# A change to a kernel

A Trainium2 kernel in Tile. Each change is traced through the code before it is run; then its result is given, and at the end why.

## The inputs

From the reference program:

~~~python
D_MODEL = 1024
BATCH = 1
SEQ = 512
DEPTH = 2
MEM_LEN = 256
GRID_W = 64
CHUNK = 128
Q_BLOCK = 128
EPS = 1e-6
GM_GROUPS = 4
GM_GROUP_DIM = 128
GM_WIDTH = GM_GROUPS * GM_GROUP_DIM
HEAD_DIM = 64
N_Q_HEADS = 8
N_KV_HEADS = 2
Q_PER_KV = N_Q_HEADS // N_KV_HEADS
ATT_WIDTH = N_Q_HEADS * HEAD_DIM
KV_WIDTH = N_KV_HEADS * HEAD_DIM
ROPE_THETA = 10000.0
MIX_WIDTH = GM_WIDTH + ATT_WIDTH
IN_WIDTH = 2 * GM_WIDTH + ATT_WIDTH + 2 * KV_WIDTH
SPLITS = (GM_WIDTH, 2 * GM_WIDTH, 2 * GM_WIDTH + ATT_WIDTH, 2 * GM_WIDTH + ATT_WIDTH + KV_WIDTH)
X_HEADS = 4
X_HEAD_DIM = D_MODEL // X_HEADS
N_EXPERTS = 16
EC_FACTOR = 2
EXPERT_FF = 1024
kernel_name = 'hybrid_gmlp_gqa_ec_encoder'
_drawn_inputs = setup_inputs
def setup_inputs(seed: int = 0) -> dict:
    key = jax.random.key(seed)
    ks = jax.random.split(key, 24)
    def nrm(k, shape, scale):
        return jax.random.normal(k, shape, jnp.float32) * scale
    def gain(k, shape):
        return 1.0 + 0.05 * jax.random.normal(k, shape, jnp.float32)
    L, D = DEPTH, D_MODEL
    return {
        'x': nrm(ks[0], (BATCH, SEQ, D), 1.0),
        'mem': nrm(ks[1], (BATCH, MEM_LEN, D), 1.0),
        'mix_norm_g': gain(ks[2], (L, D)),
        'w_in': nrm(ks[3], (L, D, IN_WIDTH), D ** -0.5),
        'gm_v_norm_g': gain(ks[4], (L, GM_WIDTH)),
        'gm_w_s': nrm(ks[5], (L, GM_GROUPS, CHUNK, CHUNK), CHUNK ** -0.5),
        'gm_b_s': gain(ks[6], (L, GM_GROUPS, CHUNK)),
        'q_norm_g': gain(ks[7], (L, HEAD_DIM)),
        'k_norm_g': gain(ks[8], (L, HEAD_DIM)),
        'branch_norm_g': gain(ks[9], (L, 2, GM_WIDTH)),
        'w_out': nrm(ks[10], (L, MIX_WIDTH, D), MIX_WIDTH ** -0.5),
        'xattn_norm_g': gain(ks[11], (L, D)),
        'mem_norm_g': gain(ks[12], (D,)),
        'xattn_w_q': nrm(ks[13], (L, D, D), D ** -0.5),
        'xattn_w_kv': nrm(ks[14], (L, D, 2 * D), D ** -0.5),
        'xattn_w_o': nrm(ks[15], (L, D, D), D ** -0.5),
        'ffn_norm_g': gain(ks[16], (L, D)),
        'w_router': nrm(ks[17], (L, D, N_EXPERTS), D ** -0.5),
        'w_gate': nrm(ks[18], (L, N_EXPERTS, D, EXPERT_FF), D ** -0.5),
        'w_up': nrm(ks[19], (L, N_EXPERTS, D, EXPERT_FF), D ** -0.5),
        'w_down': nrm(ks[20], (L, N_EXPERTS, EXPERT_FF, D), EXPERT_FF ** -0.5),
        'final_norm_g': gain(ks[21], (D,)),
    }
def setup_inputs(seed=0):
    import zlib
    import numpy as np
    out = dict(_drawn_inputs(seed))
    spreads = {}
    factors = {'xattn_norm_g': 5.971, 'mem_norm_g': 5.861, 'ffn_norm_g': 2.703}
    for name, (base, spread) in spreads.items():
        noise = np.random.default_rng([zlib.crc32(name.encode()), seed]).standard_normal(out[name].shape)
        drawn = base * np.exp(spread * noise) if base else spread * noise
        out[name] = jnp.asarray(drawn.astype(out[name].dtype))
    for name, factor in factors.items():
        out[name] = (out[name] * factor).astype(out[name].dtype)
    return out
~~~

## The kernel

This version passes the check below. Parts that the changes do not touch are left out, as marked.

~~~python
import functools
import itertools
import math
from contextlib import ExitStack
import numpy as np
import concourse.bass as bass
import concourse.mybir as mybir
F32 = mybir.dt.float32
F32R = mybir.dt.float32r
I32 = mybir.dt.int32
BF16 = mybir.dt.bfloat16
AF = mybir.ActivationFunctionType
ALU = mybir.AluOpType
AX = mybir.AxisListType
PSUM = bass.MemoryType.PSUM
P = 128
D = 1024
S = 512
L = 2
M = 256
TT = S // P
KD = D // P
NE = 16
CAP = 64
FF = 1024
NH = 8
EPS = 1e-6
class Pieces:
    def __init__(self, t):
        self.t, self.i = t, 0
    def tile(self, shape, dt, name, tag):
        i, n = self.i, shape[1]
        self.i = (i + n) % self.t.shape[1]
        return self.t[:, i:i + n]
def build(tc, a, out):
# ... lines 36 to 38 left out
    def pool(stack, name, bufs=1, **kw):
        return stack.enter_context(tc.tile_pool(name=name, bufs=bufs, reuse_waits="tile", **kw))
    base = pool(es, "base")
    wk = pool(es, "wk", 2)
    RD, RM = 4, 15
    kvp = pool(es, "kvp", 2, side="right")
    KV_FROM = 3
    ring, spare, loads = [None], [False], [0]
    ps = ent(tc.tile_pool(name="ps", bufs=4, space=PSUM))
    def bank(tag):
        return ps.tile([P, 512], F32, name=tag, tag=tag, bufs=4 if tag == "acc" else 2)
    turn = [0]
    def bank2():
        turn[0] ^= 1
        return bank("ms"[turn[0]])
    def slot(shape, dt, nm):
        loads[0] += 1
        if spare[0] and loads[0] % 8 == 0:
            return kvp.tile(shape, dt, name=nm, tag="k")
        return ring[0].tile(shape, dt, name=nm, tag="w")
    def load(src, b, c):
        t = slot([P, b, c], F32, "w")
        nc.sync.dma_start(t, src)
        return t
    def split_ps(p, hi, lo, col=None):
        if col is None:
            first = nc.scalar.activation(hi, p, AF.Copy)
            nc.vector.tensor_tensor(lo, p, hi.bitcast(F32), op=ALU.subtract)
        else:
            first = nc.scalar.activation(hi, p, AF.Copy, scale=col)
            nc.vector.scalar_tensor_tensor(lo, p, col, hi.bitcast(F32), op0=ALU.mult, op1=ALU.subtract)
        return first
    def mm3(o, lh, ll, rh, rl, start, stop):
        nc.tensor.matmul(o, lh, rh, start=start, stop=False)
        nc.tensor.matmul(o, lh, rl, start=False, stop=False)
        nc.tensor.matmul(o, ll, rh, start=False, stop=stop)
    def sumsq(dst, src, n):
        j = wk.tile([P, 512], BF16, name="junk", bufs=1)
        return nc.scalar.activation(j[:, 0:n], src, AF.Square, accum_out=dst)
    def rstd_from(dst, ssq, n, more=None):
        sh = list(ssq.shape)
        w = max(math.prod(sh[1:]), TT)
        if len(sh) == 2:
            v, t = (wk.tile([P, w], F32, name=nm, tag=f"{nm}{w}")[:, 0:sh[1]] for nm in ("nv", "nt"))
        else:
            v, t = (wk.tile(sh, F32, name=nm, tag=f"{nm}{w}") for nm in ("nv", "nt"))
# ... lines 85 to 101 left out
    def warm(n, after):
        p = bank("acc")
        for _ in range(n):
            nosync(nc.tensor.matmul(p[:, 0:P], ident, ident, start=True, stop=True), after, "fills a wait")
    def x_stats():
        return (wk.tile([P, 2, TT], F32, name="ssq_x", tag="ssq_x"), wk.tile([P, TT], F32, name="r_x", tag="r_x"))
    def half_sumsq(ssq, t, half, src=None):
        return sumsq(ssq[:, half, t:t + 1], (x if src is None else src)[:, t, half * 512:(half + 1) * 512], 512)
    def tsl(t):
        return slice(t * P, (t + 1) * P)
    def nosync(after, before, why):
        tc.add_manual_dep(after.ins, before.ins.name,
                          mybir.DependencyInfo(mybir.DependencyClass.NoSync, mybir.DependencyReason.DATA), reason=why)
    WARM = (12, (2, 1, 1, 1, 1, 1, 1, 1), 4, 3)
    x = base.tile([P, TT, D], F32, name="x")
    xin = a["x"].rearrange("(t p) d -> p t d", p=P)
    nc.sync.dma_start(x[:, 0], xin[:, 0])
    ident = base.tile([P, P], F32, name="ident")
    nc.scalar.dma_start(ident, a["cst"][:, 0:P])
    cols = base.tile([P, 80], F32, name="cols")
    nc.scalar.dma_start(cols, a["cols"])
    rkc = base.tile([P, P + 1], F32, name="rkc")
    earlier, slots = rkc[:, 0:P], rkc[:, P:]
    wrt = base.tile([P, KD, L * NE], F32, name="wrt")
    sel = base.tile([P, L, NE], F32, name="sel")
    ones = base.tile([P, 1], F32, name="ones")
    nc.vector.memset(ones, 1.0)
    ones_b = base.tile([P, 64], BF16, name="ones_b")
    nc.vector.memset(ones_b, 1.0)
    C_MIX, C_XAT, C_FFN, C_BR, C_MEM, C_BS = 0, 16, 32, 48, 64, 72
    def col(base_, l, k):
        return cols[:, base_ + l * 8 + k:base_ + l * 8 + k + 1]
    def x_transposed(hs, t, halves=(0, 1), tag=None):
        for half in halves:
            p = bank(tag) if tag else bank2()
            for kk in range(4):
                k = half * 4 + kk
                nc.tensor.transpose(p[:, tsl(kk)], x[:, t, tsl(k)], ident)
            p3 = p.rearrange("p (k s) -> p k s", k=4)
            last = split_ps(p3, hs[half][0][:, :, tsl(t)], hs[half][1][:, :, tsl(t)])
        return last
    def aT_tiles(aTp):
        return [(aTp.tile([P, 4, S], F32R, name="ah", tag="aT"), aTp.tile([P, 4, S], F32R, name="al", tag="aT"))
                for _ in range(2)]
    def stream(wp, src, c0, width, gain=None):
        kp = 2048 // width
        n = 512 // width
        v = src.rearrange("(k p) c -> p k c", p=P)
        nk = v.shape[1]
        for k0 in range(0, nk, kp):
            wt = load(v[:, k0:k0 + kp, c0:c0 + width], kp, width)
            yield from split_w(wp, wt, k0, gain)
    def split_sb(src, hi, lo, eng):
        nc.scalar.activation(hi, src, AF.Copy)
        eng.tensor_tensor(lo, src, hi.bitcast(F32), op=ALU.subtract)
    def split_w(wp, wt, k0, gain=None, eng=None):
        kp, width = wt.shape[1], wt.shape[2]
        n = 512 // width
        for s0 in range(0, kp, n):
            hi = wp.tile([P, n, width], F32R, name="wh", tag="wh")
            lo = wp.tile([P, n, width], F32R, name="wl", tag="wl")
# ... lines 163 to 168 left out
            yield [(k0 + s0 + i, hi[:, i], lo[:, i]) for i in range(n)]
    def tok_group(wp, tag, aT, src, c0, width, evac, gain=None, post=None, mids=(), by=None, parts=None):
        mids = list(mids)
        banks = [bank(tag) if tag else bank2() for _ in range(TT)]
        nk = src.shape[0] // P
        def mm(part, t):
            for k, wh, wl in part:
                h, lo = aT[k // 4]
                mm3(banks[t][:, 0:width], h[:, k % 4, tsl(t)], lo[:, k % 4, tsl(t)], wh, wl, k == 0, k == nk - 1)
        held = []
        for part in parts or stream(wp, src, c0, width, gain):
            if post is not None and part[-1][0] >= nk - 2 * len(part):
                held += part
                if part[-1][0] < nk - 1:
                    continue
                part = held
                for t in range(TT + 1):
                    if t < TT:
                        mm(part, t)
                        evac(t, banks[t][:, 0:width])
                    if t > 0:
                        post(t - 1)
                return
            for one in part:
                for t in range(TT):
                    mm([one], t)
            if mids:
                for _ in range(-(-len(mids) // ((by or nk - 2) - part[-1][0]))):
                    mids.pop(0)()
        for t in range(TT):
            evac(t, banks[t][:, 0:width])
    mem_src = a["mem"].rearrange("(t p) d -> p t d", p=P)
    def kv_tiles():
        spare[0] = False
        return kvp.tile([P, KD, M], F32, name="KT", tag="k"), kvp.tile([P, 2, D], F32, name="V", tag="k")
    rm = base.tile([P, 2], F32, name="rm")
    def mem_transposed(mem, mTh, mTl, first):
        if first:
            ssm = wk.tile([P, 2, 2], F32, name="ssm")
# ... lines 208 to 221 left out
    def kv_stream(wp, l, q):
        return stream(wp, a["xattn_w_kv"][l], q * 512, 512)
    def k_group(wp, n, mTs, KT, parts):
        ac = [bank("acc") for _ in range(4)]
        for part in parts:
            for k, wh, wl in part:
                for c in range(4):
                    mm3(ac[c][:, 0:M], wh[:, tsl(c)], wl[:, tsl(c)], mTs[0][:, k], mTs[1][:, k], k == 0, k == KD - 1)
        for c in range(4):
            nc.scalar.copy(KT[:, n * 4 + c], ac[c][:, 0:M])
    def v_group(wp, n, mTs, V, parts):
        ac = [bank("acc") for _ in range(2)]
        for part in parts:
            for k, wh, wl in part:
                for c in range(2):
                    mm3(ac[c], mTs[0][:, k, tsl(c)], mTs[1][:, k, tsl(c)], wh, wl, k == 0, k == KD - 1)
        for c in range(2):
            nc.scalar.copy(V[:, c, n * 512:(n + 1) * 512], ac[c])
    class Final:
        def __init__(self):
            (a01, self.r), (b01, _) = x_stats(), x_stats()
            self.ssq = [a01[:, 0], a01[:, 1], b01[:, 0], b01[:, 1]]
            o = [slot([P, 2, D], F32, "o") for _ in range(2)]
            self.o = [o[t // 2][:, t % 2] for t in range(TT)]
        def load_gain(self):
            self.fg = slot([P, D], F32, "fg")
            nc.sync.dma_start(self.fg, a["fg"])
        def added(self, c0, cw, t):
            i = (0, 512, 768).index(c0)
            sumsq(self.ssq[i][:, t:t + 1], x[:, t, c0:c0 + cw], cw)
            if i == 2 and t in (0, TT - 1):
                self.scale(0 if t == 0 else 1, t + 1)
        def scale(self, t0, t1):
            if t0 == 0:
                for t in range(2):
# ... lines 257 to 268 left out
    for l in range(L):
# ... lines 270 to 277 left out
        at = pool(s1, f"at{l}")
        hT = aT_tiles(aTp)
        ssq, rx = x_stats()
# ... lines 281 to 293 left out
        rows = at.tile([P, 768], F32, name="rows")
        nc.sync.dma_start(rows, a["rows"][:, l])
        wsT = at.tile([P, 4, P], F32, name="wsT")
        nc.sync.dma_start(wsT, a["wsT"][:, l * 4:(l + 1) * 4])
        rp = at.tile([P, 2, 2, TT, 64], F32, name="rp")
# ... lines 299 to 307 left out
        qd = at.tile([P, TT, 8, 64], F32, name="qd", tag="qd")
        kd = at.tile([P, TT, 2, 64], F32, name="kd")
        vv = at.tile([P, TT, P], F32, name="vv")
        sq = wk.tile([P, TT, 10], F32, name="sq")
        def qk_in(src, dst, nh, i, t, ssq):
            r = rx[:, t:t + 1]
            s3 = src.rearrange("p (h d) -> p h d", h=nh)
            raw = at.tile([P, 8, 64], F32, name="raw", tag="rj", bufs=3)[:, 0:nh]
            nc.scalar.activation(raw, s3, AF.Copy, scale=r)
            j = at.tile([P, 8, 64], F32, name="rj", tag="rj", bufs=3)[:, 0:nh]
# ... lines 318 to 321 left out
            t1 = at.tile([P, 8, 64], F32, name="rt", tag="rj", bufs=3)[:, 0:nh]
# ... lines 323 to 329 left out
        def kv_evac(t, b):
            qk_in(b[:, 0:P], kd[:, t], 2, 1, t, sq[:, t, 8:10])
            nc.scalar.activation(vv[:, t], b[:, P:M], AF.Copy, scale=rx[:, t:t + 1])
        banks = [bank2() for _ in range(TT)]
        parts = [[], []]
        def kv_mm(half, t):
            if t == 0:
                for part in split_w(wp, kv_w[half], half * 4, gmix):
                    parts[half] += part
            for k, wh, wl in parts[half]:
                h, lo = hT[half]
                mm3(banks[t][:, 0:256], h[:, k % 4, tsl(t)], lo[:, k % 4, tsl(t)], wh, wl, k == 0, k == KD - 1)
# ... lines 342 to 347 left out
        for half, t in seq:
# ... lines 349 to 352 left out
        def pair_transposed(src, h):
            p = bank("m")
            for t in range(TT):
                nc.tensor.transpose(p[:, tsl(t)], src[:, t, h:h + 2].rearrange("p h d -> p (h d)"), ident)
            return p
        HALF = (slice(0, 64), slice(64, P))
        ks = []
        def k_scaled():
            rk = wk.tile([P, TT, 2], F32, name="rk")
            rstd_from(rk, sq[:, :, 8:10], 64)
            nc.vector.tensor_tensor(kd, kd, rk[:, :, :, None].broadcast_to([P, TT, 2, 64]), op=ALU.mult)
        kp = []
        def k_stack(i):
            if i == 0:
                kp.append(pair_transposed(kd, 0))
            p, own, other = kp[0], HALF[i], HALF[1 - i]
            kh = at.tile([P, S], F32R, name="kh", bufs=2)
            kl = at.tile([P, S], F32R, name="kl", bufs=2)
            split_ps(p[own], kh[own], kl[own])
            nc.scalar.activation(kh[other], p[own], AF.Copy)
            nc.vector.tensor_tensor(kl[other], p[own], kh[own].bitcast(F32), op=ALU.subtract)
            ks.append((kh, kl))
        def rest():
            pass
# ... lines 377 to 379 left out
        qsc = wk.tile([P, TT, 8], F32, name="qsc")
        rstd_from(qsc, sq[:, :, 0:8], 64)
        nqsc = wk.tile([P, TT, 8], F32, name="nqsc")
        nc.vector.tensor_scalar(nqsc, qsc, -0.125, None, op0=ALU.mult)
        nc.vector.tensor_scalar(qsc, qsc, 0.125, None, op0=ALU.mult)
        ath = atp.tile([P, 4, S], F32R, name="ath", tag="a2")
        atl = atp.tile([P, 4, S], F32R, name="atl", tag="a2")
        sqs = at.tile([P, S], F32, name="sqs")
        last_exp = [None]
        def q_stack(h):
            p = pair_transposed(qd, h)
            both = []
            for i in range(2):
                own, other = HALF[i], HALF[1 - i]
                qs = at.tile([P, S], F32R, name="qs", bufs=3)
                nc.scalar.activation(qs[own], p[own], AF.Copy)
                nc.vector.tensor_tensor(qs[other], p[own], qs[own].bitcast(F32), op=ALU.subtract)
                both.append(qs)
            return both
        def probs(h, qs, t):
# ... lines 400 to 403 left out
            m = wk.tile([P, 1], F32, name="m", bufs=4)
            nc.vector.tensor_reduce(m, s, axis=AX.X, op=ALU.max)
            nb = wk.tile([P, 1], F32, name="nb", bufs=4)
            nc.vector.tensor_tensor(nb, m, nqsc[:, t, h:h + 1], op=ALU.mult)
            pt = at.tile([P, S], F32, name="P", bufs=7)
            rs = wk.tile([P, 1], F32, name="rs", bufs=4)
            last_exp[0] = nc.scalar.activation(pt, s, AF.Exp, bias=nb, scale=qsc[:, t, h:h + 1], accum_out=rs)
            ri = wk.tile([P, 1], F32, name="ri", bufs=4)
# ... lines 412 to 414 left out
        def p_transposed(Ps, kt):
            p = bank("m")
            for t in range(TT):
                nc.tensor.transpose(p[:, tsl(t)], Ps[t][:, tsl(kt)], ident)
            o = at.tile([P, S], F32, name="PT", bufs=5)
            nc.scalar.copy(o, p)
            return o
        def pv_step(pv, hp, kt, pair):
            kvh = hp // 2
            for i in range(2):
                nc.tensor.matmul(pv[i * 64:(i + 1) * 64], vv[:, kt, kvh * 64:(kvh + 1) * 64], pair[i],
                                 start=kt == 0, stop=kt == TT - 1)
        def pv_out(pv, hp):
            if hp == 0:
                nc.scalar.activation(sqs, pv, AF.Square)
            else:
                sqt = at.tile([P, S], F32, name="sqt", tag="rj", bufs=3)
                nc.scalar.activation(sqt, pv, AF.Square)
                nc.gpsimd.tensor_tensor(sqs, sqs, sqt, op=ALU.add)
            split_ps(pv, ath[:, hp], atl[:, hp], col(C_BR, l, 4 + hp))
# ... lines 435 to 453 left out
        v = at.tile([P, TT, S], F32, name="v")
        u = at.tile([P, TT, S], F32, name="u", tag="qd")
        ssv = wk.tile([P, TT], F32, name="ssv")
        tok_group(wp, "acc", hT, w_in, 512, 512,
                  lambda t, b: nc.vector.tensor_scalar(v[:, t], b, rx[:, t:t + 1], None, op0=ALU.mult), gmix)
        def gelu(dst, src, **kw):
            g = nc.scalar.activation(dst, src, AF.Gelu_apprx_tanh, **kw)
            nosync(g, last_exp, "one table switch")
# ... lines 462 to 465 left out
        rv = wk.tile([P, TT], F32, name="rv")
# ... lines 467 to 470 left out
        r_at = wk.tile([P, TT], F32, name="r_at")
# ... lines 472 to 474 left out
        rstd_from(r_at, pss[:, 0:TT], 512)
        def out_proj(tag, pair, r0, n, r, **kw):
            def evac(t, b):
                xs_ = x[:, t, n * 512:(n + 1) * 512]
                nc.vector.scalar_tensor_tensor(xs_, b, r[:, t:t + 1], xs_, op0=ALU.mult, op1=ALU.add)
            tok_group(wp, tag, [pair], a["w_out"][l][r0:r0 + 512], n * 512, 512, evac, **kw)
        ssg = wk.tile([P, TT], F32, name="ssg")
        r_gm = wk.tile([P, TT], F32, name="r_gm")
        gmh = aTp.tile([P, 4, S], F32R, name="gmh", tag="aT")
        gml = aTp.tile([P, 4, S], F32R, name="gml", tag="aT")
# ... lines 485 to 496 left out
        for t in range(TT):
            sumsq(ssg[:, t:t + 1], u[:, t], 512)
        rstd_from(r_gm, ssg, 512)
        s1.close()
        out_proj("acc", (ath, atl), 512, 0, r_at)
        out_proj("acc", (ath, atl), 512, 1, r_at)
        if l == 0:
            mTs = [atp.tile([P, KD, M], F32R, name="mT", tag="a2") for _ in range(2)]
            mem_transposed(load(mem_src, 2, D), *mTs, first=True)
            KT, V = kv_tiles()
        out_proj("acc", (gmh, gml), 0, 0, r_gm)
        s3 = ExitStack()
        xb = pool(s3, f"xb{l}")
        hT = [(aTp.tile([P, 4, S], F32R, name="ah", tag="aT"), aTp.tile([P, 4, S], F32R, name="al", tag="aT")),
              (xb.tile([P, 4, S], F32R, name="ah1", tag="ah1"), xb.tile([P, 4, S], F32R, name="al1", tag="al1"))]
        ssq, rx = x_stats()
        def x1_done(half):
            def f(t):
                x_transposed(hT, t, (half,))
                half_sumsq(ssq, t, half)
            return f
        out_proj("acc", (gmh, gml), 0, 1, r_gm, post=x1_done(1),
                 mids=[functools.partial(x1_done(0), t) for t in range(TT)])
        rstd_from(rx, ssq[:, 0], D, ssq[:, 1])
        xsc = wk.tile([P, TT], F32, name="xsc")
        nc.vector.tensor_scalar(xsc, rx, 1.0 / 16.0, None, op0=ALU.mult)
        nxsc = wk.tile([P, TT], F32, name="nxsc")
# ... lines 524 to 527 left out
        qh = xb.tile([P, KD, S], F32R, name="qh")
        ql = xb.tile([P, KD, S], F32R, name="ql")
        def q_group(n):
            ac = [bank("acc") for _ in range(4)]
            for part in stream(wp, a["xattn_w_q"][l], n * 512, 512, (C_XAT, l)):
                for k, wh, wl in part:
                    h, lo = hT[k // 4]
                    for c in range(4):
                        mm3(ac[c], wh[:, tsl(c)], wl[:, tsl(c)], h[:, k % 4], lo[:, k % 4], k == 0, k == KD - 1)
            for c in range(4):
                split_ps(ac[c], qh[:, n * 4 + c], ql[:, n * 4 + c])
        def scores(hp):
            Ps, kk = [], []
            for i in range(2):
                h = 2 * hp + i
                hi = xb.tile([P, 2, M], F32R, name="kh", bufs=2)
                lo = xb.tile([P, 2, M], F32R, name="kl", bufs=2)
                split_ps(KT[:, 2 * h:2 * h + 2], hi, lo)
                kk.append((hi, lo))
            for t in range(TT):
                s = bank("s")
                for i in range(2):
                    h = 2 * hp + i
                    for c in range(2):
                        mm3(s[:, i * M:(i + 1) * M], qh[:, 2 * h + c, tsl(t)], ql[:, 2 * h + c, tsl(t)],
                            kk[i][0][:, c], kk[i][1][:, c], c == 0, c == 1)
                m = wk.tile([P, 2], F32, name="m2", bufs=4)
                nc.vector.tensor_reduce(m, s.rearrange("p (i m) -> p i m", i=2), axis=AX.X, op=ALU.max)
                nb = wk.tile([P, 2], F32, name="nb2", bufs=4)
                nc.vector.tensor_scalar(nb, m, nxsc[:, t:t + 1], None, op0=ALU.mult)
                pt = xb.tile([P, 2, M], F32, name="P", bufs=8)
                rs = wk.tile([P, 2], F32, name="rs2", bufs=4)
# ... lines 560 to 562 left out
                ri = wk.tile([P, 2], F32, name="ri2", bufs=4)
                nc.vector.reciprocal(ri, rs)
                for i in range(2):
                    nc.vector.tensor_scalar(pt[:, i], pt[:, i], ri[:, i:i + 1], None, op0=ALU.mult)
                Ps.append(pt)
            return Ps
        q_group(0)
# ... lines 570 to 576 left out
        for hp, Ps in ((0, P0), (1, P1)):
            oh = aTp.tile([P, 4, S], F32R, name="oh", tag="aT")
            ol = aTp.tile([P, 4, S], F32R, name="ol", tag="aT")
            for i in range(2):
                h = 2 * hp + i
                Vh = xb.tile([P, 2, M], F32R, name="Vh", tag="kh", bufs=2)
                Vl = xb.tile([P, 2, M], F32R, name="Vl", tag="kl", bufs=2)
                split_ps(V[:, :, h * M:(h + 1) * M], Vh, Vl)
                PT = []
                pp = xb.tile([P, 4, S], F32R, name="PT4", tag=("ah1", "al1")[i])
                for mt in range(2):
                    p = bank("m")
                    for t in range(TT):
                        nc.tensor.transpose(p[:, tsl(t)], Ps[t][:, i, tsl(mt)], ident)
                    ph, pl = pp[:, 2 * mt], pp[:, 2 * mt + 1]
                    split_ps(p, ph, pl)
                    PT.append((ph, pl))
                for c in range(2):
                    o = bank("acc")
                    for mt in range(2):
                        mm3(o, Vh[:, mt, tsl(c)], Vl[:, mt, tsl(c)], PT[mt][0], PT[mt][1], mt == 0, mt == 1)
                    split_ps(o, oh[:, 2 * i + c], ol[:, 2 * i + c])
            oT.append((oh, ol))
        s3.close()
        s2.close()
        rst = ExitStack()
        ring[0] = pool(rst, f"ringm{l}", RM, side="right")
        spare[0] = True
        def o_evac(n):
            def f(t, b):
                xs_ = x[:, t, n * 512:(n + 1) * 512]
                nc.vector.tensor_tensor(xs_, b, xs_, op=ALU.add)
            return f
        tok_group(wp, "acc", oT, a["xattn_w_o"][l], 0, 512, o_evac(0))
        ssq, rx = x_stats()
        plg, pl = bank("s"), bank("s")
        pl = pl[:, 0:2 * TT * NE].rearrange("p (h t e) -> p h t e", h=2, t=TT)
        lgA = wk.tile([P, TT, NE], F32, name="lgA", bufs=1)
        xt2 = pool(dense, f"x2t{l}", 2)
        x2t = {}
        def x2_transposed(t, half):
            p = bank("m")
            for kk in range(4):
                nc.tensor.transpose(p[:, tsl(kk)], x[:, t, tsl(half * 4 + kk)], ident)
            half_sumsq(ssq, t, half)
            x2t[t, half] = xt2.tile([P, 4, P], F32, name="x2t")
            nc.scalar.copy(x2t[t, half], p.rearrange("p (k s) -> p k s", k=4))
        def x2_logits(t, half):
            for kk in range(4):
                nc.tensor.matmul(plg[kk * 32:(kk + 1) * 32, tsl(t)], wrt[:, half * 4 + kk], x2t[t, half][:, kk],
                                 start=True, stop=True)
            part = xt2.tile([P, P], F32, name="lgp", bufs=1)
            nc.scalar.copy(part, plg[:, tsl(t)])
            pe[0] = nc.tensor.matmul(pl[:, half, t], part, sel[:, l], start=True, stop=True)
            if half == 0 and t == TT - 1:
                nc.scalar.copy(lgA, pl[:, 0])
        def x2_done(t):
            x2_transposed(t, 1)
            if t > 0:
                x2_logits(t - 1, 1)
        mids = [(0, 0), (0, 1), (1, 0), (0, 2), (1, 1), (0, 3), (1, 2), (1, 3)]
        tok_group(wp, "acc", oT, a["xattn_w_o"][l], 512, 512, o_evac(1), post=x2_done,
                  mids=[functools.partial((x2_transposed, x2_logits)[f], t, 0) for f, t in mids])
        x2_logits(TT - 1, 1)
        dense.close()
        wps.close()
        mo = ExitStack()
        ext = pool(mo, f"ext{l}", 2)
        mp = pool(mo, f"mo{l}")
        lg = mp.tile([P, TT, NE], F32, name="lg", tag="hs0")
        sm = wk.tile([P, TT], F32, name="sm")
        aff = mp.tile([P, TT, NE // 2, 3], F32, name="aff")
        def bc(v):
            return v[:, :, None].broadcast_to([P, TT, NE])
        rstd_from(rx, ssq[:, 0], D, ssq[:, 1])
        nc.vector.tensor_tensor(lg, pl[:, 1], lgA, op=ALU.add)
        nc.vector.tensor_reduce(sm, lg, axis=AX.X, op=ALU.max)
        nc.vector.tensor_tensor(lg, lg, bc(sm), op=ALU.subtract)
        nc.vector.tensor_tensor(lg, lg, bc(rx), op=ALU.mult)
        nc.scalar.activation(lg, lg, AF.Exp)
        nc.vector.tensor_reduce(sm, lg, axis=AX.X, op=ALU.add)
        nc.vector.reciprocal(sm, sm)
        nc.vector.tensor_tensor(aff[:, :, :, 1:3], lg.rearrange("p t (r e) -> p t r e", e=2),
                                sm[:, :, None, None].broadcast_to([P, TT, NE // 2, 2]), op=ALU.mult)
        nc.gpsimd.tensor_copy(aff[:, :, :, 0:1], rx[:, :, None, None].broadcast_to([P, TT, NE // 2, 1]))
        last_row = [None]
        cnt, oSs = {}, {}
        def rank_rows(pr):
            ab = [mp.tile([P, S], F32, name="ab", tag=f"hs{e}") for e in range(2)]
            for e in range(2):
                p = bank2()
                for t in range(TT):
                    pe[0] = nc.tensor.transpose(p[:, tsl(t)], aff[:, t, pr, 1 + e:2 + e].broadcast_to([P, P]), ident)
                last_row[0] = nc.scalar.copy(ab[e], p)
                if e == 0:
                    first = p
            return ab + [first]
        def rank_compare(pr, e, ab):
            res = []
            for j in range(TT):
                src = ab[2] if pr == 0 and e == 0 and j == 0 else ab[e]
                c = mp.tile([P, S + P], BF16, name="cmp", bufs=4)
                own = aff[:, j, pr, 1 + e:2 + e]
                w = (j + 1) * P
                nc.vector.tensor_scalar(c[:, 0:w], src[:, 0:w], own, None, op0=ALU.is_lt)
                if w < S:
                    nc.vector.tensor_scalar(c[:, w:S], src[:, w:S], own, None, op0=ALU.is_le)
                if pr == 0 and e == 0 and j < 3:
                    if j == 0:
                        tie = mp.tile([P, 3, P], BF16, name="tie", tag="xkl", bufs=2)
                        for i in range(3):
                            nc.gpsimd.tensor_scalar(tie[:, i], ab[e][:, tsl(i)], aff[:, i, pr, 1 + e:2 + e], None,
                                                    op0=ALU.is_equal)
                        nc.gpsimd.tensor_tensor(tie, tie, earlier[:, None, :].broadcast_to([P, 3, P]), op=ALU.mult)
                    res.append((c[:, 0:S], tie[:, j]))
                else:
                    nc.vector.scalar_tensor_tensor(c[:, S:], ab[e][:, tsl(j)], own, earlier,
                                                   op0=ALU.is_equal, op1=ALU.mult)
                    res.append((c[:, 0:S], c[:, S:]))
            return res
        def rank_count(pr, e, cs, fill=()):
            if e == 0:
                cnt[pr] = bank2()
            o = cnt[pr][e * 64:(e + 1) * 64]
            for j, (c, _) in enumerate(cs):
                if fill:
                    warm(fill[e * 4 + j], pe[0])
                pe[0] = nc.tensor.matmul(o, ones_b, c, start=j == 0, stop=False)
            for j, (_, c) in enumerate(cs):
                pe[0] = nc.tensor.matmul(o[:, tsl(j)], ones_b, c, start=False, stop=j == TT - 1)
            if e == 1:
                oSs[pr] = mp.tile([P, S], F32R, name="oS", bufs=2)
                p = cnt.pop(pr)
                for h in range(2 if pr == 0 else 1):
                    hs_ = slice(h * M, S if pr else (h + 1) * M)
                    nc.vector.tensor_scalar(oSs[pr][:, hs_], p[:, hs_], slots, None, op0=ALU.is_equal)
        wg_, wu_, wd_ = a["w_gate"][l], a["w_up"][l], a["w_down"][l]
        def wload(src, e, k0, c0, cw=512, kw=4):
            if not xs and c0 > 0 and k0 == 4 and e % 2 and src is not wd_:
                t = ext.tile([P, 4, 512], F32, name="w", tag="x")
                nc.sync.dma_start(t, src[e].rearrange("(k p) c -> p k c", p=P)[:, k0:k0 + 4, c0:c0 + cw])
                return t
            return load(src[e].rearrange("(k p) c -> p k c", p=P)[:, k0:k0 + kw, c0:c0 + cw], kw, cw)
        rsl = mp.tile([P, 8], F32, name="rsl")
        gx = mp.tile([P, 8], F32, name="gx")
        def slot_scalars(pr, oG):
            p = bank2()
            for t in range(TT):
                nc.tensor.matmul(p[:, 0:3], oG[:, t].bitcast(F32), aff[:, t, pr], start=t == 0, stop=t == TT - 1)
            nc.vector.tensor_copy(rsl[:, pr:pr + 1], p[:, 0:1])
            for e in range(2):
                sl = slice(e * 64, (e + 1) * 64)
                nc.vector.tensor_copy(gx[sl, pr:pr + 1], p[sl, 1 + e:2 + e])
        def gather(pr, src):
            oG = mp.tile([P, TT, P], F32R, name="oG")
            p = bank2()
            for t in range(TT):
                pe[0] = nc.tensor.transpose(p[:, tsl(t)], oSs[pr][:, tsl(t)].bitcast(F32), ident)
            for h in range(2 if pr == 0 else 1):
                h2 = slice(h * 2, TT if pr else (h + 1) * 2)
                nc.scalar.copy(oG[:, h2], p.rearrange("p (t s) -> p t s", t=TT)[:, h2])
            if pr == 0:
                warm(WARM[3], pe[0])
            xT = mp.tile([P, KD, P], F32, name="xT")
            def step(c):
                f = slice(c * M, (c + 1) * M)
                p = bank2()
                for t0 in (0, 2):
                    xkh = mp.tile([P, 2, M], F32R, name="xkh", bufs=2)
                    xkl = mp.tile([P, 2, M], F32R, name="xkl", bufs=2)
                    nc.scalar.activation(xkh, src[t0 // 2][:, :, f], AF.Copy)
                    eng = nc.vector if pr == 0 and c == 1 else nc.gpsimd
                    eng.tensor_tensor(xkl, src[t0 // 2][:, :, f], xkh.bitcast(F32), op=ALU.subtract)
                    for t in range(2):
                        nc.tensor.matmul(p[:, 0:M], oG[:, t0 + t], xkh[:, t], start=t0 + t == 0, stop=False)
                        nc.tensor.matmul(p[:, 0:M], oG[:, t0 + t], xkl[:, t], start=False, stop=t0 + t == TT - 1)
                xg = mp.tile([P, M], F32, name="xg")
                nc.scalar.copy(xg, p[:, 0:M])
                return xg
            def turned(c, xg):
                p = bank2()
                for i in range(2):
                    nc.tensor.transpose(p[:, tsl(i)], xg[:, tsl(i)], ident)
                g2 = cols[:, C_FFN + l * 8 + 2 * c:C_FFN + l * 8 + 2 * c + 2]
                nc.vector.tensor_tensor(xT[:, 2 * c:2 * c + 2], p[:, 0:M].rearrange("p (i s) -> p i s", i=2),
                                        g2[:, :, None].broadcast_to([P, 2, P]), op=ALU.mult)
            return oG, xT, lambda c: turned(c, step(c))
        warm(WARM[0], pe[0])
        ab = rank_rows(0)
        for e in range(2):
            cs = rank_compare(0, e, ab)
            rank_count(0, e, cs, WARM[1])
        warm(WARM[2], pe[0])
        oG, xT, step = gather(0, (x[:, 0:2], x[:, 2:4]))
        xs = []
        for pr in range(NE // 2):
# ... lines 773 to 777 left out
            def later(i, f, *args):
                todo[i].append(functools.partial(f, *args))
            if q < NE // 2:
                later(0, lambda: rr.extend(rank_rows(q)))
                for e in range(2):
                    later(e, lambda e: cc.update({e: rank_compare(q, e, rr)}), e)
                    later(e + 1, lambda e: rank_count(q, e, cc[e]), e)
                later(3, lambda: gg.extend(gather(q, xs)))
                for c in range(4):
                    later(4 + c, lambda c: gg[2](c), c)
                later(7, lambda: slot_scalars(q, gg[0]))
            def between(i):
                for f in todo[i]:
                    f()
            hTs = [None, None]
            def hidden(n, ga, ua):
                hs = mp.tile([P, 512], F32, name="hs", tag=f"hs{n}")
                nc.scalar.activation(hs, ga, AF.Silu, scale=rs1)
                nc.vector.scalar_tensor_tensor(hs, ua, rs1, hs, op0=ALU.mult, op1=ALU.mult)
                return hs
            def hidden_transposed(n, hs):
                p = bank2()
                for j in range(4):
                    nc.tensor.transpose(p[:, tsl(j)], hs[:, tsl(j)], ident)
                hTs[n] = mp.tile([P, 4, P], F32, name=f"hT{n}")
                nc.vector.tensor_copy(hTs[n], p.rearrange("p (j s) -> p j s", j=4))
            def scatter(c0, cw, y):
                yh = mp.tile([P, 512], F32R, name="yh", tag="xkh", bufs=2)[:, 0:cw]
                yl = mp.tile([P, 512], F32R, name="yl", tag="xkl", bufs=2)[:, 0:cw]
                split_ps(y, yh, yl, gx[:, pr:pr + 1])
                def add():
                    for t in range(TT):
                        o = bank2()[:, 0:cw]
                        nc.tensor.matmul(o, oSs[pr][:, tsl(t)], yh, start=True, stop=False)
                        nc.tensor.matmul(o, oSs[pr][:, tsl(t)], yl, start=False, stop=True)
                        xs_ = x[:, t, c0:c0 + cw]
                        nc.vector.tensor_tensor(xs_, o, xs_, op=ALU.add)
                        if final is not None:
                            final.added(c0, cw, t)
                return add
            hss = []
            for n in range(2):
                acc = [bank("acc") for _ in range(2)]
                for k0 in (0, 4):
                    ws = {(gi, e): wload(src, ee[e], k0, n * 512) for e in range(2) for gi, src in enumerate((wg_, wu_))}
                    if pr == 0 and n == 0:
                        step(k0 // 2)
                    for gi in range(2):
                        for k in range(k0, k0 + 4):
                            if pr == 0 and n == 0 and gi == 0 and k == k0 + 1:
                                step(k0 // 2 + 1)
                            for e in range(2):
                                nc.tensor.matmul(acc[gi][e * 64:(e + 1) * 64], xT[:, k, e * 64:(e + 1) * 64],
                                                 ws[gi, e][:, k - k0], start=k == 0, stop=k == KD - 1)
                    if n == 1 and k0 == 0:
                        hidden_transposed(0, hss[0])
                    between(2 * n + k0 // 4)
                    if pr == 0 and n == 0 and k0 == 4:
                        slot_scalars(0, oG)
                    if pr == 0 and n == 1 and k0 == 4:
                        for i in range(2):
                            xs.append(ext.tile([P, 2, D], F32, name="xs", tag="x"))
                            nc.scalar.copy(xs[i], x[:, 2 * i:2 * i + 2])
                hss.append(hidden(n, *acc))
            parts = ((0, 512), (512, 512)) if q < NE // 2 else ((0, 512), (512, 256), (768, 256))
            final = Final() if q == NE // 2 and l + 1 == L else None
            for n, (c0, cw) in enumerate(parts):
                y = bank("acc")[:, 0:cw]
                for k0, kw in ((0, 4), (4, 4)) if n < 2 else ((0, 4), (4, 2), (6, 2)):
                    wd = [wload(wd_, ee[e], k0, c0, cw, kw) for e in range(2)]
                    for k in range(k0, k0 + kw):
                        for e in range(2):
                            nc.tensor.matmul(y[e * 64:(e + 1) * 64], hTs[k // 4][:, k % 4, e * 64:(e + 1) * 64],
                                             wd[e][:, k - k0], start=k == 0, stop=k == KD - 1)
                    if n == 0 and k0 == 0:
                        hidden_transposed(1, hss[1])
                    if n < 2:
                        between(4 + 2 * n + k0 // 4)
                    if n > 0 and k0 == 0:
                        add()
                if final is not None and n + 1 == len(parts):
                    final.load_gain()
                add = scatter(c0, cw, y)
            add()
            between(8)
            if gg:
                oG, xT, step = gg
            if l + 1 < L and KV_FROM <= pr < KV_FROM + 4:
                n = pr - KV_FROM
                if n == 0:
                    mTs = [slot([P, KD, M], F32R, "mT") for _ in range(2)]
                    kvw = Pieces(slot([P, 4, 512], F32R, "wkv"))
                    KT, V = kv_tiles()
                    mem_transposed(load(mem_src, 2, D), *mTs, first=False)
                (k_group if n < 2 else v_group)(kvw, n % 2, mTs, KT if n < 2 else V, kv_stream(kvw, l + 1, n))
            oSs.pop(pr)
        mo.close()
        rst.close()
    es.close()
_BIG = ("w_in", "w_out", "xattn_w_q", "xattn_w_kv", "xattn_w_o", "w_gate", "w_up", "w_down")
def host_arrays(inp):
# ... lines 879 to 883 left out
    def cols(v):
        return v.reshape(-1, P).T
# ... lines 886 to 892 left out
    row = np.stack([np.concatenate([g["gm_v_norm_g"][l]] + qk[4 * l:4 * l + 4]) for l in range(L)])
    arr["rows"] = np.ascontiguousarray(np.broadcast_to(row, (P,) + row.shape))
    arr["fg"] = np.ascontiguousarray(np.broadcast_to(g["final_norm_g"], (P, D)))
    arr["wsT"] = np.ascontiguousarray(g["gm_w_s"].transpose(3, 0, 1, 2).reshape(P, L * 4, P))
    arr["wrt"] = np.ascontiguousarray(g["w_router"].reshape(L, KD, P, NE).transpose(2, 1, 0, 3).reshape(P, KD, L * NE))
    arr["sel"] = np.ascontiguousarray(np.tile(np.eye(32, dtype=f), (4, 1)).reshape(P, L, NE))
    t = np.arange(S)
# ... lines 900 to 909 left out
def kernel(**inputs):
# ... lines 911 to 913 left out
    arr = host_arrays(inputs)
    nc = bacc.Bacc("TRN2", target_bir_lowering=False, num_devices=1)
    a = {k: nc.dram_tensor("i_" + k, v.shape, mybir.dt.from_np(v.dtype), kind="ExternalInput").ap()
         for k, v in arr.items()}
    out = nc.dram_tensor("o_x", (S, D), F32, kind="ExternalOutput").ap()
# ... lines 919 to 923 left out
~~~

## The check

Each version is built for the chip and then run in the instruction-level simulator with its race detector on. The run must end, and the outputs must be finite and agree with the reference within bounds. A version can fail by a data race, a semaphore race, a deadlock, NaN or inf, wrong values, a read of memory that it has not written, or a refusal by the build. The simulator fills memory that was never written with NaN and refuses most reads of bytes that still belong to an earlier tile. Tile gives a tile its slot at its first write; tiles of one tag take their slots in the order in which the code first writes them, while other ready work may be reordered; a deadlock over slots is found when the kernel is built.

## Change 1, to the kernel above

~~~diff
--- before.py
+++ after.py
@@ -604,8 +604,10 @@
         spare[0] = True
         def o_evac(n):
             def f(t, b):
-                xs_ = x[:, t, n * 512:(n + 1) * 512]
-                nc.vector.tensor_tensor(xs_, b, xs_, op=ALU.add)
+                w = 256 if n and t == TT - 1 else 512
+                for c in range(0, 512, w):
+                    xs_ = x[:, t, n * 512 + c:n * 512 + c + w]
+                    nc.vector.tensor_tensor(xs_, b[:, c:c + w], xs_, op=ALU.add)
             return f
         tok_group(wp, "acc", oT, a["xattn_w_o"][l], 0, 512, o_evac(0))
         ssq, rx = x_stats()
@@ -615,29 +617,51 @@
         xt2 = pool(dense, f"x2t{l}", 2)
         x2t = {}
         def x2_transposed(t, half):
-            p = bank("m")
-            for kk in range(4):
-                nc.tensor.transpose(p[:, tsl(kk)], x[:, t, tsl(half * 4 + kk)], ident)
-            half_sumsq(ssq, t, half)
             x2t[t, half] = xt2.tile([P, 4, P], F32, name="x2t")
-            nc.scalar.copy(x2t[t, half], p.rearrange("p (k s) -> p k s", k=4))
+            nq = 2 if half and t == TT - 1 else 1
+            w = 4 // nq
+            for q in range(nq):
+                p = bank("m" if nq == 1 else "acc")
+                for kk in range(w):
+                    nc.tensor.transpose(p[:, tsl(kk)], x[:, t, tsl(half * 4 + q * w + kk)], ident)
+                c0 = half * 512 + q * w * P
+                if nq == 2 and q == 0:
+                    part = wk.tile([P, 1], F32, name="m", bufs=4)
+                    sumsq(part, x[:, t, c0:c0 + w * P], w * P)
+                    nc.vector.tensor_tensor(ssq[:, 0, t:t + 1], ssq[:, 0, t:t + 1], part, op=ALU.add)
+                else:
+                    sumsq(ssq[:, half, t:t + 1], x[:, t, c0:c0 + w * P], w * P)
+                (nc.vector.tensor_copy if q else nc.scalar.copy)(
+                    x2t[t, half][:, q * w:(q + 1) * w], p[:, 0:w * P].rearrange("p (k s) -> p k s", k=w))
+        lgp = {}
         def x2_logits(t, half):
             for kk in range(4):
-                nc.tensor.matmul(plg[kk * 32:(kk + 1) * 32, tsl(t)], wrt[:, half * 4 + kk], x2t[t, half][:, kk],
-                                 start=True, stop=True)
-            part = xt2.tile([P, P], F32, name="lgp", bufs=1)
-            nc.scalar.copy(part, plg[:, tsl(t)])
-            pe[0] = nc.tensor.matmul(pl[:, half, t], part, sel[:, l], start=True, stop=True)
-            if half == 0 and t == TT - 1:
-                nc.scalar.copy(lgA, pl[:, 0])
+                pe[0] = nc.tensor.matmul(plg[kk * 32:(kk + 1) * 32, tsl(t)], wrt[:, half * 4 + kk], x2t[t, half][:, kk],
+                                         start=True, stop=True)
+            if half == 1:
+                lgp[t] = xt2.tile([P, P], F32, name="lgp", bufs=1)
+                nc.scalar.copy(lgp[t], plg[:, tsl(t)])
+            elif t == TT - 1:
+                lgp[0] = xt2.tile([P, 4, P], F32, name="lg0", tag="x2t")
+                nc.scalar.copy(lgp[0], plg.rearrange("p (t s) -> p t s", t=TT))
+        def x2_summed(t, half):
+            pe[0] = nc.tensor.matmul(pl[:, half, t], lgp[t] if half else lgp[0][:, t], sel[:, l], start=True, stop=True)
+        def half0_summed():
+            for t in range(TT):
+                x2_summed(t, 0)
+            nc.scalar.copy(lgA, pl[:, 0])
         def x2_done(t):
             x2_transposed(t, 1)
+            if t > 1:
+                x2_summed(t - 2, 1)
             if t > 0:
                 x2_logits(t - 1, 1)
         mids = [(0, 0), (0, 1), (1, 0), (0, 2), (1, 1), (0, 3), (1, 2), (1, 3)]
         tok_group(wp, "acc", oT, a["xattn_w_o"][l], 512, 512, o_evac(1), post=x2_done,
-                  mids=[functools.partial((x2_transposed, x2_logits)[f], t, 0) for f, t in mids])
+                  mids=[functools.partial((x2_transposed, x2_logits)[f], t, 0) for f, t in mids] + [half0_summed])
+        x2_summed(TT - 2, 1)
         x2_logits(TT - 1, 1)
+        x2_summed(TT - 1, 1)
         dense.close()
         wps.close()
         mo = ExitStack()
@@ -659,28 +683,28 @@
         nc.vector.tensor_tensor(aff[:, :, :, 1:3], lg.rearrange("p t (r e) -> p t r e", e=2),
                                 sm[:, :, None, None].broadcast_to([P, TT, NE // 2, 2]), op=ALU.mult)
         nc.gpsimd.tensor_copy(aff[:, :, :, 0:1], rx[:, :, None, None].broadcast_to([P, TT, NE // 2, 1]))
-        last_row = [None]
         cnt, oSs = {}, {}
         def rank_rows(pr):
             ab = [mp.tile([P, S], F32, name="ab", tag=f"hs{e}") for e in range(2)]
+            n = 2 if pr == 0 else 1
             for e in range(2):
-                p = bank2()
-                for t in range(TT):
-                    pe[0] = nc.tensor.transpose(p[:, tsl(t)], aff[:, t, pr, 1 + e:2 + e].broadcast_to([P, P]), ident)
-                last_row[0] = nc.scalar.copy(ab[e], p)
-                if e == 0:
-                    first = p
-            return ab + [first]
+                for h in range(n):
+                    p, w = bank2(), TT // n
+                    for t in range(h * w, (h + 1) * w):
+                        pe[0] = nc.tensor.transpose(p[:, tsl(t - h * w)],
+                                                    aff[:, t, pr, 1 + e:2 + e].broadcast_to([P, P]), ident)
+                    (nc.vector.tensor_copy if h and e == 0 else nc.scalar.copy)(
+                        ab[e][:, h * w * P:(h + 1) * w * P], p[:, 0:w * P])
+            return ab
         def rank_compare(pr, e, ab):
             res = []
             for j in range(TT):
-                src = ab[2] if pr == 0 and e == 0 and j == 0 else ab[e]
                 c = mp.tile([P, S + P], BF16, name="cmp", bufs=4)
                 own = aff[:, j, pr, 1 + e:2 + e]
                 w = (j + 1) * P
-                nc.vector.tensor_scalar(c[:, 0:w], src[:, 0:w], own, None, op0=ALU.is_lt)
+                nc.vector.tensor_scalar(c[:, 0:w], ab[e][:, 0:w], own, None, op0=ALU.is_lt)
                 if w < S:
-                    nc.vector.tensor_scalar(c[:, w:S], src[:, w:S], own, None, op0=ALU.is_le)
+                    nc.vector.tensor_scalar(c[:, w:S], ab[e][:, w:S], own, None, op0=ALU.is_le)
                 if pr == 0 and e == 0 and j < 3:
                     if j == 0:
                         tie = mp.tile([P, 3, P], BF16, name="tie", tag="xkl", bufs=2)
@@ -728,29 +752,41 @@
                 sl = slice(e * 64, (e + 1) * 64)
                 nc.vector.tensor_copy(gx[sl, pr:pr + 1], p[sl, 1 + e:2 + e])
         def gather(pr, src):
+            split = {}
+            def split_tokens(c):
+                f = slice(c * M, (c + 1) * M)
+                split[c] = []
+                early = pr == 0 and c == 1
+                for i in range(2):
+                    kw = [dict(tag=f"hT{i}"), dict(tag=f"hs{i}")] if early else [dict(bufs=2)] * 2
+                    xkh = mp.tile([P, 2, M], F32R, name="xkh", **kw[0])
+                    xkl = mp.tile([P, 2, M], F32R, name="xkl", **kw[1])
+                    nc.scalar.activation(xkh, src[i][:, :, f], AF.Copy)
+                    eng = nc.vector if early else nc.gpsimd
+                    eng.tensor_tensor(xkl, src[i][:, :, f], xkh.bitcast(F32), op=ALU.subtract)
+                    split[c].append((xkh, xkl))
+            if pr == 0:
+                split_tokens(0)
+                split_tokens(1)
             oG = mp.tile([P, TT, P], F32R, name="oG")
-            p = bank2()
-            for t in range(TT):
-                pe[0] = nc.tensor.transpose(p[:, tsl(t)], oSs[pr][:, tsl(t)].bitcast(F32), ident)
-            for h in range(2 if pr == 0 else 1):
-                h2 = slice(h * 2, TT if pr else (h + 1) * 2)
-                nc.scalar.copy(oG[:, h2], p.rearrange("p (t s) -> p t s", t=TT)[:, h2])
+            n = 2 if pr == 0 else 1
+            for h in range(n):
+                p, w = bank2(), TT // n
+                for t in range(w):
+                    pe[0] = nc.tensor.transpose(p[:, tsl(t)], oSs[pr][:, tsl(h * w + t)].bitcast(F32), ident)
+                nc.scalar.copy(oG[:, h * w:(h + 1) * w], p[:, 0:w * P].rearrange("p (t s) -> p t s", t=w))
             if pr == 0:
                 warm(WARM[3], pe[0])
             xT = mp.tile([P, KD, P], F32, name="xT")
-            def step(c):
-                f = slice(c * M, (c + 1) * M)
+            def gathered(c):
+                if c not in split:
+                    split_tokens(c)
                 p = bank2()
-                for t0 in (0, 2):
-                    xkh = mp.tile([P, 2, M], F32R, name="xkh", bufs=2)
-                    xkl = mp.tile([P, 2, M], F32R, name="xkl", bufs=2)
-                    nc.scalar.activation(xkh, src[t0 // 2][:, :, f], AF.Copy)
-                    eng = nc.vector if pr == 0 and c == 1 else nc.gpsimd
-                    eng.tensor_tensor(xkl, src[t0 // 2][:, :, f], xkh.bitcast(F32), op=ALU.subtract)
-                    for t in range(2):
-                        nc.tensor.matmul(p[:, 0:M], oG[:, t0 + t], xkh[:, t], start=t0 + t == 0, stop=False)
-                        nc.tensor.matmul(p[:, 0:M], oG[:, t0 + t], xkl[:, t], start=False, stop=t0 + t == TT - 1)
-                xg = mp.tile([P, M], F32, name="xg")
+                for t in range(TT):
+                    xkh, xkl = split[c][t // 2]
+                    nc.tensor.matmul(p[:, 0:M], oG[:, t], xkh[:, t % 2], start=t == 0, stop=False)
+                    nc.tensor.matmul(p[:, 0:M], oG[:, t], xkl[:, t % 2], start=False, stop=t == TT - 1)
+                xg = mp.tile([P, M], F32, name="xg", tag="cmp", bufs=4)
                 nc.scalar.copy(xg, p[:, 0:M])
                 return xg
             def turned(c, xg):
@@ -760,7 +796,11 @@
                 g2 = cols[:, C_FFN + l * 8 + 2 * c:C_FFN + l * 8 + 2 * c + 2]
                 nc.vector.tensor_tensor(xT[:, 2 * c:2 * c + 2], p[:, 0:M].rearrange("p (i s) -> p i s", i=2),
                                         g2[:, :, None].broadcast_to([P, 2, P]), op=ALU.mult)
-            return oG, xT, lambda c: turned(c, step(c))
+            def step(c, more=None):
+                xgs = [gathered(i) for i in (c, more) if i is not None]
+                for i, xg in zip((c, more), xgs):
+                    turned(i, xg)
+            return oG, xT, step
         warm(WARM[0], pe[0])
         ab = rank_rows(0)
         for e in range(2):
@@ -821,11 +861,11 @@
                 for k0 in (0, 4):
                     ws = {(gi, e): wload(src, ee[e], k0, n * 512) for e in range(2) for gi, src in enumerate((wg_, wu_))}
                     if pr == 0 and n == 0:
-                        step(k0 // 2)
+                        step(0, 1) if k0 == 0 else step(2)
                     for gi in range(2):
                         for k in range(k0, k0 + 4):
-                            if pr == 0 and n == 0 and gi == 0 and k == k0 + 1:
-                                step(k0 // 2 + 1)
+                            if pr == 0 and n == 0 and gi == 0 and k == 5:
+                                step(3)
                             for e in range(2):
                                 nc.tensor.matmul(acc[gi][e * 64:(e + 1) * 64], xT[:, k, e * 64:(e + 1) * 64],
                                                  ws[gi, e][:, k - k0], start=k == 0, stop=k == KD - 1)
~~~

### Trace

1. The hunks in order.
 - `o_evac`: for n=1, t=3 the add into `x` becomes two 256-column adds.
 - `x2_transposed`: the last token tile of half 1 goes in two parts through `acc` banks, with a `wk` scalar under tag `m`, a DVE add into `ssq`, and a DVE copy.
 - `x2_logits`, `x2_summed`, `half0_summed`: the `sel` matmul is split off; `lg0` sits under tag `x2t`, `lgp` has one buffer; banks `plg` and `pl`.
 - `mids` grows to nine entries.
 - `rank_rows`: pair 0 uses two banks per row; the PSUM row and `last_row` go. `rank_compare` reads `ab[e]` always.
 - `gather`: `split_tokens` uses tags `xkh`, `xkl`, `hT0/1`, `hs0/1`; `oG` goes through two banks for pair 0; `xg` moves to tag `cmp`, `bufs=4`.
 - `step(c, more)` and its calls in the expert loop.

2. `o_evac`. With n=1, t=3, `w` is 256 and c is 0, 256: columns 512..767 and 768..1023 of `x`, from `b[:, 0:256]` and `b[:, 256:512]`. Every other call has c=0 only. DVE with one PSUM input and one SBUF input is legal.

3. Do nine `mids` all run? `xattn_w_o` has nk=8 and one k per part; parts 6 and 7 are held. The pops after k=0..5 are ceil(9/6)=2, ceil(7/5)=2, ceil(5/4)=2, 1, 1, 1, nine in all. `half0_summed` runs after k=5, before any `x2_done`.

4. Can the two `acc` banks in `x2_transposed(3, 1)` starve? The group holds all four `acc` slots, but `post(3)` runs at t=4, after `evac(0)` to `evac(3)`. Tiles five and six take evacuated slots. The transposes fill 256 columns each, and `x2t` columns 0:2 and 2:4 are both written. The q=0 sum goes to `part`, then onto `ssq[:, 0, 3:4]`, which `x2_transposed(3, 0)` wrote. The q=1 sum goes to `ssq[:, 1, 3]`. `rstd_from` takes both halves. Tag `m` in `wk` has the same [P, 1] shape and four buffers. The values hold.

5. `x2t` with two slots: half 0 writes tiles 0 and 1, tile 0 is read, tile 2, tile 1 read, tile 3, tile 2 read, tile 3 read, then `lg0` takes the slot of tile 2. `half0_summed` reads `lg0` before `x2_transposed(1, 1)` needs that slot. `lgp` with one buffer: `x2_logits(0,1)` writes, `x2_summed(0, 1)` at t=2 reads before `x2_logits(1, 1)`; the tail runs summed 2, logits 3, summed 3. The dictionary entry `lgp[0]` is replaced only after half 0 is done.

6. `plg` and `pl`: every matmul is `start=True, stop=True`, so nothing accumulates across columns. The Trainium skill's PSUM page says that such a start clears the bits of the bank and quadrants, not the data, so earlier columns survive for the copy of `lg0` and for `lgA`. Wrong values do not arise here.

7. `rank_rows(0)`: h=0 and 1, w=2; `p[:, tsl(t - h * w)]` covers 0:256, and the copies fill `ab[e]` 0:256 and 256:512. It returns two rows, and `rank_compare` indexes only those. No printed line reads `last_row` any more.

8. `split_tokens(1)` for pair 0 borrows `hT0`, `hs0`, `hT1`, `hs1`, all 2048 bytes per partition. `hs0` and `hs1` held `ab`, last read in `rank_compare(0, 1)`, which precedes `gather(0, ...)`. The borrowed tiles are read in `step(0, 1)`, before `between(0)` writes the next `ab` and before `hidden_transposed(0, ...)`. That is sound. `tie` under `xkl` is last read in `rank_count(0, 0)`, also earlier.

9. Does `yh` block the pair of `xkh` tiles at `between(6)`, before `add()`? One slot holds `yh`, the other takes the first `xkh`. Its matmuls t=0, 1 need nothing of the second, so they can issue and free that slot for it. No cycle follows. `gather(q, xs)` reads `xs` only inside `step`, after it is filled.

10. `xg` under `cmp`: who holds the four slots when it is written? The `cmp` order around pair 0 is four tiles of `rank_compare(0, 0)`, four of `rank_compare(0, 1)`, then `xg` 0 and 1 from `step(0, 1)`. All of those have their readers in place: `rank_count` for the first eight, and the transposes of `turned` for the two `xg`. At n=0, k0=0, `between(0)` then runs `todo[0]`: `rank_rows(1)` and `rank_compare(1, 0)`, which writes four `cmp` tiles, filling the tag. (The line setting `q` is left out; its uses show the next pair.)

11. Their readers: `later(e + 1, lambda e: rank_count(q, e, cc[e]), e)` puts `rank_count(1, 0)` in `todo[1]`, run by `between(1)` at the end of n=0, k0=4. But k0=4 opens with `step(2)`, and `step(3)` follows at k=5. So `xg` 2 comes fifth, while all four slots belong to comparison tiles whose matmuls are later in the code.

12. Could `rank_count(1, 0)` be reordered ahead and free a slot? Its first matmul writes `cnt[pr] = bank2()`. The `bank2` sequence, calling the alternating tags a and b, is: `gathered(2)` a, `turned(2)` b, `gathered(3)` a, `turned(3)` b, `cnt[1]` a. Each tag has two banks. The two `gathered` banks are freed only by `nc.scalar.copy(xg, p[:, 0:M])`, which needs `xg` 2 and 3, hence `cmp` slots. `cnt[1]` is third in tag a and must be first written after both, so it finds no bank.

13. The cycle: the copy into `xg` 2 waits for a `cmp` release; that release waits for the matmuls into `cnt[1]`; `cnt[1]` waits for the bank of `gathered(2)`; that bank waits for the copy into `xg` 2. Were the parity the other way, `cnt[1]` would follow `turned(2)` in tag b, whose transposes read `xg` 2, so the cycle would stay. Delaying `gathered(3)` does not help, as its bank must be written before `cnt[1]`. In the old code `xg` had its own tag and drained without `cmp`.

14. For later pairs `step` runs at `between(4)` to `between(7)`, after `rank_count(q, 1)` in `todo[2]`, so only pair 0 is caught. That is in layer 0 and is met on every schedule that keeps the tag order. Nothing earlier fails in steps 2 to 9. The forecast is a deadlock over slots between tag `cmp` and the `bank2` banks, found at build.

Verdict before the run: it deadlocks (chance of passing: 4 in 100).

### Result

The version deadlocked.

~~~text
DeadlockException: Deadlock detected!
Tile xs_4171 (needed by I-4172, InstTensorCopy from kernel.py::880) is waiting for a slot of tag 'x' of pool 'ext0' (bufs=2); all of that tag's slots are held by w_4143, w_4145.
Tile xg_4016 (needed by I-4017, InstTensorCopy from kernel.py::790) is waiting for a slot of tag 'cmp' of pool 'mo0' (bufs=4); all of that tag's slots are held by cmp_3976, cmp_3980, cmp_3984, cmp_3988.
Tile m_4061 (needed by I-4062, InstMatmult from kernel.py::728) is waiting for a slot of tag 'm' (without tag= or offset=, a tile's tag is its name) of pool 'ps' (bufs=2); all of that tag's slots are held by m_4007, m_4032.
Tile w_4381 (needed by I-4382, InstDMACopy from kernel.py::61) is waiting for a slot of tag 'w' (without tag= or offset=, a tile's tag is its name) of pool 'ringm0' (bufs=15); all of that tag's slots are held by w_3991, w_3993, w_3995, w_3997, w_4139, w_4141, w_4179, w_4181, w_4221, w_4223, w_4263, w_4312, w_4314, w_4377, w_4379.
Tile w_4524 (needed by I-4525, InstDMACopy from kernel.py::61) is waiting for a slot of tag 'k' of pool 'kvp' (bufs=2); all of that tag's slots are held by w_4261, w_4430.
If the tiles on a line above must be live at the same time, raise bufs= for their tag or give some of them another tag.
  line 959, in kernel: with tile.TileContext(nc) as tc:
~~~

## Trying a fix

Steps 10 to 13 found it: `xg_4016` is `xg` 2 of pair 0, the holders `cmp_3976` to `cmp_3988` are `rank_compare(1, 0)`, and `m_4061` is `cnt[1]` behind the `gathered` banks `m_4007`, `m_4032`. The `x`, `w` and `k` lines are the stall's likely consequences. Only `xg` 1 needs the loan.

~~~diff
--- before.py
+++ after.py
@@ -787,5 +787,6 @@
                     nc.tensor.matmul(p[:, 0:M], oG[:, t], xkh[:, t % 2], start=t == 0, stop=False)
                     nc.tensor.matmul(p[:, 0:M], oG[:, t], xkl[:, t % 2], start=False, stop=t == TT - 1)
-                xg = mp.tile([P, M], F32, name="xg", tag="cmp", bufs=4)
+                kw = dict(tag="cmp", bufs=4) if pr == 0 and c == 1 else dict(tag="xg")
+                xg = mp.tile([P, M], F32, name="xg", **kw)
                 nc.scalar.copy(xg, p[:, 0:M])
                 return xg
~~~

`xg` 2 and 3 now follow `xg` 0 in their own slot, freed by transposes already written, so both `gathered` banks drain before `cnt[1]`. `xg` 1 borrows `cmp` ahead of `rank_compare(1, 0)`, keeping `step(0, 1)` paired. The single `xg` slot restores the old 1024 bytes per partition, which fitted before. A remaining risk is a fault hidden behind this one, chiefly the two `xkh` slots shared with `yh`; step 9's order makes that small. Chance of passing: 87 in 100.

The patched version passed the check.

The run confirms that the build no longer deadlocks and that values and races pass; the patched version was not run on a chip. The patch cures the cycle and gives up the saved `xg` slot, 1024 bytes per partition, as all but `xg` 1 of pair 0 leave `cmp`. "Only `xg` 1 needs the loan" says too much. By the printed code, `xg` 1 in the single slot under tag `xg` would wait for the transposes of `turned(0)`, which need nothing of `xg` 1, so no cycle would follow; the loan only spares it that wait. That layout is another mend, untried.

## Why change 1 failed

The rule comes from the check's text: tiles of one tag are first written in code order, so a tile cannot pass those ahead of it and, when they hold all of that tag's slots, must wait until one of them releases a slot. Readers that come later in the code may still run first and release it, unless, as with `cnt[1]` here, they wait for something that the tile's own write must free. The kernel before the change had the same order of `between(0)`, `step(2)`, `step(3)` and `between(1)`; `xg` under its own tag, freed by `turned`, protected it.

On a chip. The build stops while the instructions are being ordered, so no program exists and nothing reaches a chip.

The trace in hindsight. Steps 10 to 13 hold and decided the case. Recounted: the nine `mids` pop as 2, 2, 2, 1, 1, 1; the borrowed tiles are 2 x 256 x 4 = 2048 bytes per partition; `cnt[1]` is third in its bank tag, counted from `gathered(2)`.

Step 10 rests on the left-out line that sets `q`, and says so; the message's holders bear its reading out. Step 4 rests partly on the left-out lines of `rstd_from`. Steps 2 to 9 concern lines that the patched version keeps, and its pass agrees with them.

To carry over. When a tile is moved into a tag shared with other tiles, list that tag's first writes in code order and find the reader that frees each slot. If a reader comes later in the code than the new tile, check whether that reader needs something, such as a PSUM bank, that the new tile's write must free.
